# A change to a kernel

A Trainium2 kernel in raw Bass. Each change is traced through the code before it is run; then its result is given, and at the end why.

## The inputs

From the reference program:

~~~python
D_MODEL = 1024
BATCH = 1
SEQ = 2048
DEPTH = 1
DEC_BATCH = 1
DEC_SEQ = 32
PAST_LEN = 512
CHUNK = 64
MIX_WIDTH = D_MODEL
POOL_WIDTH = MIX_WIDTH // 2
POOL_WINDOWS = (2, 4, 8, 16)
POOL_GROUPS = len(POOL_WINDOWS)
POOL_GROUP_WIDTH = POOL_WIDTH // POOL_GROUPS
POOL_HIST = max(POOL_WINDOWS) - 1
SB_WIDTH = MIX_WIDTH - POOL_WIDTH
SB_HEAD_DIM = 64
SB_HEADS = SB_WIDTH // SB_HEAD_DIM
SB_SCALE = 1.0 / math.sqrt(SB_HEAD_DIM)
QBLOCK = 128
D_FF = int(math.ceil(8 * D_MODEL / 3 / 256)) * 256
DEEPNORM_ALPHA = (2 * DEPTH) ** 0.25
DEEPNORM_BETA = (8 * DEPTH) ** -0.25
LN_EPS = 1e-5
kernel_name = "pool_stickbreak_hybrid_stream_step"
_drawn_inputs = setup_inputs
def setup_inputs(seed: int = 0) -> dict:
    key = jax.random.key(seed)
    kk = jax.random.split(key, 20)
    f32 = jnp.float32
    nrm = lambda k, shape: jax.random.normal(k, shape, f32)
    v_col = jnp.concatenate([jnp.ones((POOL_WIDTH + 2 * SB_WIDTH,), f32),
                             jnp.full((SB_WIDTH,), DEEPNORM_BETA, f32)])
    return {
        "x_prompt": nrm(kk[0], (BATCH, SEQ, D_MODEL)),
        "x_sample": nrm(kk[1], (DEC_BATCH, DEC_SEQ, D_MODEL)),
        "cache_k": nrm(kk[2], (DEPTH, DEC_BATCH, PAST_LEN, SB_HEADS, SB_HEAD_DIM)),
        "cache_v": DEEPNORM_BETA * nrm(kk[3], (DEPTH, DEC_BATCH, PAST_LEN, SB_HEADS, SB_HEAD_DIM)),
        "state_pool": nrm(kk[4], (DEPTH, DEC_BATCH, POOL_HIST, POOL_WIDTH)),
        "c_prompt": nrm(kk[5], (BATCH, D_MODEL)),
        "c_sample": nrm(kk[6], (DEC_BATCH, D_MODEL)),
        "w_ada": 0.5 * D_MODEL ** -0.5 * nrm(kk[7], (DEPTH, D_MODEL, 6 * D_MODEL)),
        "b_ada": 0.02 * nrm(kk[8], (DEPTH, 6 * D_MODEL)),
        "w_in": D_MODEL ** -0.5 * nrm(kk[9], (DEPTH, D_MODEL, POOL_WIDTH + 3 * SB_WIDTH)) * v_col,
        "w_pool": POOL_GROUP_WIDTH ** -0.5 * nrm(kk[10], (DEPTH, POOL_GROUPS, POOL_GROUP_WIDTH, POOL_GROUP_WIDTH)),
        "pool_scale": 1.0 + 0.1 * nrm(kk[11], (DEPTH, POOL_WIDTH)),
        "w_o": DEEPNORM_BETA * MIX_WIDTH ** -0.5 * nrm(kk[12], (DEPTH, MIX_WIDTH, D_MODEL)),
        "ln1_g": 1.0 + 0.02 * nrm(kk[13], (DEPTH, D_MODEL)),
        "ln1_b": 0.02 * nrm(kk[14], (DEPTH, D_MODEL)),
        "w_gu": D_MODEL ** -0.5 * nrm(kk[15], (DEPTH, D_MODEL, 2 * D_FF)),
        "w_down": DEEPNORM_BETA * D_FF ** -0.5 * nrm(kk[16], (DEPTH, D_FF, D_MODEL)),
        "ln2_g": 1.0 + 0.02 * nrm(kk[17], (DEPTH, D_MODEL)),
        "ln2_b": 0.02 * nrm(kk[18], (DEPTH, D_MODEL)),
    }
def setup_inputs(seed=0):
    import zlib
    import numpy as np
    out = dict(_drawn_inputs(seed))
    spreads = {}
    factors = {'cache_k': 8.0,
     'cache_v': 7.297,
     'state_pool': 4.718,
     'pool_scale': 5.304,
     'ln1_g': 20.531,
     'ln1_b': 21.55,
     'ln2_g': 23.292,
     'ln2_b': 23.719,
     'w_gu': 3.612,
     'w_down': 3.615}
    for name, (base, spread) in spreads.items():
        noise = np.random.default_rng([zlib.crc32(name.encode()), seed]).standard_normal(out[name].shape)
        drawn = base * np.exp(spread * noise) if base else spread * noise
        out[name] = __import__('jax').numpy.asarray(drawn.astype(out[name].dtype))
    for name, factor in factors.items():
        out[name] = (out[name] * factor).astype(out[name].dtype)
    return out
~~~

## The kernel

This version passes the check below. Parts that the changes do not touch are left out, as marked.

~~~python
import concourse.bass as bass
from concourse import mybir
from contextlib import ExitStack
f32 = mybir.dt.float32
f16 = mybir.dt.float16
bf16 = mybir.dt.bfloat16
i32 = mybir.dt.int32
ALU = mybir.AluOpType
ACT = mybir.ActivationFunctionType
AX = mybir.AxisListType
RMAX = bass.bass_isa.ReduceOp.max
P = 128
D = 1024
KD = D // P
SEQ = 2048
NT = SEQ // P
TS = 32
TOK = SEQ + TS
PAST = 512
# ... lines 20 to 22 left out
HD = 64
NH = SBW // HD
NPAIR = NH // 2
FF = 2816
NF = FF // P
BLK = 512
# ... lines 29 to 35 left out
def encoder_step(nc, x_prompt, x_sample, cache_k, cache_v, state_pool, c_prompt, c_sample,
# ... lines 37 to 41 left out
    with ctx:
        def sb(name, shape, dt):
            return ctx.enter_context(nc.sbuf_tensor(name, shape, dt))
        def sem(name):
            return ctx.enter_context(nc.semaphore(name))
# ... lines 47 to 54 left out
        ident = sb("ident", [P, P], f32)
        ident_b = sb("ident_b", [P, P], bf16)
        mask_b = sb("mask_b", [P, P], bf16)
        ln2_rows = sb("ln2_rows", [P, 2, D], f32)
        mod_t = sb("mod_t", [P, 6, KD, 2], f32)
        col = sb("col", [P, 88], f32)
        small = sb("small", [P, 112], f32)
# ... lines 62 to 65 left out
        hidden_t = sb("hidden_t", [P, KD, 2, TOK], f16)
        WORK = 33400
        work = sb("work", [P, WORK], f32)
        ps = ctx.enter_context(nc.psum_tensor("ps", [P, 8, 512], f32))
        def w32(at, n):
            assert at + n <= WORK, (at, n)
            return work[:, at:at + n]
        def w16(at, n):
            assert at + n // 2 <= WORK, (at, n)
            return work[:, at:at + n // 2].bitcast(f16)
        C_NEGHALF, C_SH, C_FH, C_SH2, C_FH2 = 0, 1, 2, 3, 4
        C_SGU, C_SWD, C_SWO, C_SMIX = 5, 6, 7, 8
        C_FGU, C_FWD, C_FWO, C_FMIX, C_SHID, C_FHID = 9, 10, 11, 12, 13, 14
        C_F1, C_F2, C_FWOMIX, C_FDOWN = 15, 16, 17, 18
        C_W = 20
        C_EPS = 19
        C_PSCALE = 24
        C_BOUND = 28
        C_POOLMAX = 36
        C_VMAX = 40
        C_TS, C_TF = 64, 72
        C_ZNOW = 61
        C_SPARE = 63
        C_Z = 80
        C_INV = 46
        def c1(i, n=1):
            return col[:, i:i + n]
# ... lines 93 to 108 left out
        B_S = [w32(12352, UW), w32(14464, UW)]
# ... lines 110 to 122 left out
        C_POOL = w32(16400, TOK)
# ... lines 124 to 130 stand in the diff
        C_VN = w32(23856, 512)
        C_SST = w32(24368, 128)
# ... lines 133 to 135 left out
        C_CKT = w32(28720, 2048).rearrange("p (h t) -> p h t", h=4)
        C_SP = [w32(30768, 548), w32(31316, 548)]
        C_SA = [w32(31864, 544), w32(32408, 544)]
# ... lines 139 to 151 left out
        E_HID = w16(0, NF * 2 * 768).rearrange("p (j h t) -> p j h t", j=NF, h=2)
# ... lines 153 to 155 left out
        E_STAT = [w32(22400 + 16 * i, 16) for i in range(3)]
# ... lines 157 to 170 stand in the diff
                 for at in (24624, 25648, 26672, 27696, 22576, 23600, 28720, 29744, 30768)]
# ... lines 172 to 178 left out
        misc_in, ln_in = sem("misc_in"), sem("ln_in")
# ... lines 180 to 207 left out
        z_mm, sg_set, be_set, scan_set, prod_set = (sem("z_mm"), sem("sg_set"), sem("be_set"),
                                                    sem("scan_set"), sem("prod_set"))
# ... lines 210 to 218 stand in the diff
        dx_in = [sem("dx_in0"), sem("dx_in1")]
        d_mm, d_mo, d_res, d_aggr1, d_rstd1 = sem("d_mm"), sem("d_mo"), sem("d_res"), sem("d_aggr1"), sem("d_rstd1")
        d_x1, d_aggr2, d_rstd2, d_xhat = sem("d_x1"), sem("d_aggr2"), sem("d_rstd2"), sem("d_xhat")
        x1_stored = [sem("x1_stored0"), sem("x1_stored1")]
        d_tr, d_full, d_hi, d_lo = sem("d_tr"), sem("d_full"), sem("d_hi"), sem("d_lo")
        gu_raw, gu_hi, gu_lo = [sem("gu_raw0"), sem("gu_raw1")], sem("gu_hi"), sem("gu_lo")
        gu_mm, sig_set, hid_set, hid_hi, hid_lo = sem("gu_mm"), sem("sig_set"), sem("hid_set"), sem("hid_hi"), sem("hid_lo")
        wd_raw = [sem(f"wd_raw{i}") for i in range(3)]
        wd_hi, wd_lo, dn_mm = sem("wd_hi"), sem("wd_lo"), sem("dn_mm")
        t_sum, tok_sum, c_set, add_set = sem("t_sum"), sem("tok_sum"), sem("c_set"), sem("add_set")
# ... lines 229 to 234 left out
            def done(self, ins):
                ins.then_inc(self.sem, 1)
                self.n += 1
            def wait(self):
                if self.reg is None:
                    self.eng.wait_ge(self.sem, self.n)
                else:
                    self.eng.wait_ge(self.sem, (self.reg - self.lo) * self.per + self.n)
# ... lines 243 to 254 left out
        NU = len(UNITS)
        NTILE = 4 * NU * NH
# ... lines 257 to 273 left out
        HID_AT = (0, 2 * NF, 4 * NF, 6 * NF)
# ... lines 275 to 281 left out
        PASSES = [((0, 3), (1, 0), (2, 1)), ((3, 2), (4, 3), (5, 1)), ((6, 3), (7, 0), (8, 1)),
# ... lines 283 to 289 stand in the diff
            return gu_raw[m == 1 or m and m % 2 == 0], 32 * ((m + m % 2) // 2 + 1 - m % 2 if m != 1 else 1)
# ... lines 291 to 294 left out
        def stored_n(m):
# ... lines 296 to 306 stand in the diff
        GS_STEPS = [steps_from(first_slab(grp)) for grp in range(3)]
        GS_MM = [{key: at + 1 for at, key in enumerate(steps)} for steps in GS_STEPS]
# ... lines 309 to 311 left out
# ... lines 312 to 318 stand in the diff
            return E_BLKS[grp][half][0] - E_BLKS[grp][0][0]
# ... lines 320 to 373 left out
        def _(sp):
# ... lines 375 to 635 left out
            for grp in range(3):
# ... lines 637 to 654 left out
                first, second = PASSES[2 * grp], PASSES[2 * grp + 1]
                if grp == 0:
                    sp.wait_ge(gu_mm, MM_AT[1])
                    for n in range(3):
                        x1_in(n)
                    sp.dma_start(ln2_rows[:, 0, :], ln2_g[0:1, :].partition_broadcast(P)).then_inc(ln_in, 16)
                    sp.dma_start(ln2_rows[:, 1, :], ln2_b[0:1, :].partition_broadcast(P)).then_inc(ln_in, 16)
                    for g in range(NF):
# ... lines 663 to 691 left out
        def _(pool):
# ... lines 693 to 698 left out
            own.done(pool.affine_select(out=mask_b[:, :], in_=mask_b[:, :], compare_op=ALU.is_ge, fill=0.0,
# ... lines 700 to 705 stand in the diff
            own.done(pool.memset(c1(C_EPS), EPS))
            own.wait()
# ... lines 708 to 730 left out
            def product(m):
# ... lines 732 to 735 left out
                if kc == b:
# ... lines 737 to 739 left out
                    own.wait()
# ... lines 741 to 765 stand in the diff
# ... lines 766 to 771 left out
            def weight_sums(m, pair):
# ... lines 773 to 782 left out
                else:
# ... lines 784 to 786 left out
                    pool.tensor_tensor(sum_home(m, 3), b21, sum_home(m, 1), ALU.subtract).then_inc(t_sum, 1)
# ... lines 788 to 793 stand in the diff
# ... lines 794 to 797 left out
            def lo_hid(grp, j, blk):
                cols, n = blk_cols(grp, blk), blk_width(grp, blk)
                pool.wait_ge(hid_hi, hid_n(grp, j, blk))
                pool.tensor_tensor(E_HID[:, j, 1, cols:cols + n], E_H[:, 0:n], E_HID[:, j, 0, cols:cols + n],
# ... lines 802 to 848 stand in the diff
# ... lines 849 to 853 left out
                def pool_step(out, a, b, op):
                    own.done(pool.tensor_tensor(out, a, b, op))
                    own.wait()
                def split(q, k, full):
                    k0, at = token_sum(q)
                    hi, lo = [hidden_t[:, k0 + k, hl, at:at + n] for hl in range(2)]
                    own.done(pool.tensor_copy(hi, full))
                    own.wait()
                    return pool.tensor_tensor(lo, full, hi, ALU.subtract)
# ... lines 863 to 880 left out
            for grp in range(3):
                for j in range(NF):
# ... lines 883 to 908 stand in the diff
# ... lines 909 to 926 left out
        def _(act):
# ... lines 928 to 1091 left out
            def pool_high(g, q):
# ... lines 1093 to 1095 left out
                else:
                    at = slice(SEQ, TOK)
                act.activation(hidden_t[:, g, 0, at], C_POOL[:, at], ACT.Identity, scale=c1(C_SMIX)).then_inc(pool_hi, 1)
# ... lines 1099 to 1105 stand in the diff
            plus(0)
# ... lines 1107 to 1110 left out
            for m in range(NTILE + 9):
# ... lines 1112 to 1121 left out
                if NTILE - 3 <= m < NTILE + 5:
                    wo_high(m - NTILE + 3)
# ... lines 1124 to 1130 stand in the diff
            def tile_d(t, s, first=False, rows=P, group=0):
                act.wait_ge(d_tr, t + 1)
# ... lines 1133 to 1143 left out
            def sum_split(m, pair):
                if m == 0 and pair == 0:
# ... lines 1146 to 1151 stand in the diff
                for i in range(2 * pair, 2 * pair + 2):
# ... lines 1153 to 1158 stand in the diff
                if m > 1:
                    act.wait_ge(hid_set, m - 1)
# ... lines 1161 to 1165 left out
            def copy1(grp, j):
                n = half_width(grp)
                act.wait_ge(gu_mm, product_n(grp, 1, j))
                if j >= first_slab(grp) + 2:
                    act.wait_ge(hid_set, half_n(grp, 0, j - 2))
                elif grp == 0:
# ... lines 1172 to 1190 stand in the diff
                if j > first_slab(grp):
                    act.wait_ge(hid_set, half_n(grp, 1, j - 1))
                elif grp:
                    act.wait_ge(e_res, 6 * grp)
                act.activation(E_SIG2[:, 0:n], E_C1[j % 2][:, 0:n], ACT.Sigmoid, scale=c1(C_F1)).then_inc(sig_set, 1)
            def sigmoid2(grp, j):
# ... lines 1197 to 1203 stand in the diff
                if (grp, half, j) == (0, 1, NF - 3):
                    act.wait_ge(gu_lo, std_n(NF - 2))
# ... lines 1206 to 1212 stand in the diff
                    act.wait_ge(wd_lo, g - 2)
# ... lines 1214 to 1234 left out
            def load_split(g):
# ... lines 1236 to 1243 left out
                        act.wait_ge(wd_lo, NF)
# ... lines 1245 to 1251 stand in the diff
                    tile_d(15, 1, False, P, 0)
                else:
                    gu_split(j + 1, (j + 1) % 2, 2 * j)
                hidden(0, j, 0)
# ... lines 1256 to 1272 stand in the diff
                    gu_split(j + 1, (j + 1) % 2, product_n(0, 3, j - 1) if j > CUT else 2 * CUT)
# ... lines 1274 to 1326 left out
        def _(v):
            own = Steps(v, dve)
            def step(ins):
                own.done(ins)
                own.wait()
# ... lines 1332 to 1583 left out
            def head_out(blk):
# ... lines 1585 to 1593 stand in the diff
                    at = slice(BLK * q, BLK * (q + 1))
# ... lines 1595 to 1626 left out
            for m in range(NTILE + 10):
# ... lines 1628 to 1647 left out
                if m == FIN_SPREAD + 12:
# ... lines 1649 to 1665 stand in the diff
                v.wait_ge(so_mm, 1)
# ... lines 1667 to 1717 left out
            def sum_low(m, pair):
                for i in range(2 * pair, 2 * pair + 2):
                    v.wait_ge(gu_hi, sum_n(m, i))
# ... lines 1721 to 1751 stand in the diff
# ... lines 1752 to 1770 left out
            def hidden(grp, j, blk):
# ... lines 1772 to 1778 left out
                v.scalar_tensor_tensor(E_H[:, 0:n], up, c1(C_F2), E_T[:, 0:n],
                                       ALU.mult, ALU.mult).then_inc(hid_set, 1)
            def gate1(grp, j):
# ... lines 1782 to 1788 stand in the diff
                v.wait_ge(sig_set, HID_AT[grp] + 2 * j + 1)
                own.done(v.scalar_tensor_tensor(E_C1[j % 2][:, 0:n], E_C1[j % 2][:, 0:n], c1(C_F1), E_SIG2[:, 0:n],
                                                ALU.mult, ALU.mult))
            def up2(grp, j):
# ... lines 1793 to 1803 stand in the diff
                v.scalar_tensor_tensor(E_C3[:, 0:n], E_C3[:, 0:n], c1(C_F2), E_SIG2[:, 0:n],
                                       ALU.mult, ALU.mult).then_inc(hid_set, 1)
            def hidden1(grp, j):
# ... lines 1807 to 1814 stand in the diff
                home = E_DHL[slab_home(g)]
                v.scalar_tensor_tensor(home[:, 1, :], draw_home(g), c1(C_SWD), home[:, 0, :],
# ... lines 1817 to 1850 left out
            for grp in range(3):
                g0 = 2 * NF * grp
                for j in range(NF):
# ... lines 1854 to 1884 stand in the diff
# ... lines 1885 to 1932 left out
        def _(pe):
# ... lines 1934 to 2093 left out
            def weigh(k):
# ... lines 2095 to 2105 left out
                pe.matmul(ps[r:r + HD, 6 + b % 2, j0:BLK], C_V[e][:, 4 * kc + kt, :], C_AT[k % 4][:, j0:BLK],
                          start=(kc == b and kt < 2), stop=(kc == 0 and kt >= 2),
                          skip_group_check=True).then_inc(av_mm, 1)
            def first_mix(k):
# ... lines 2110 to 2116 stand in the diff
                        mm = pe.matmul(ps[:, n, :], hidden_t[:, k, xh, tile_cols(0)], D_WO[k][:, wh, 512 * n:512 * (n + 1)],
# ... lines 2118 to 2145 left out
            first_mix(7)
# ... lines 2147 to 2158 stand in the diff
                    h = 4 * g + i
                    r = slice(HD * (h % 2), HD * (h % 2) + HD)
                    o = slice(TS * i, TS * i + TS)
# ... lines 2162 to 2176 stand in the diff
                    g, i, hp = h // 4, h % 4, h // 2
# ... lines 2178 to 2190 left out
            def turn(t, s, src, ready, done, bank0, free, rows=P):
                pe.wait_ge(ready, t + 1)
                pe.wait_ge(free, t) if t else pe.wait_ge(gate_set, 1)
                for k in range(KD):
                    mm = pe.transpose(ps[:, bank0 + k // 4, (k % 4) * P:(k % 4) * P + rows],
# ... lines 2196 to 2202 stand in the diff
                    for k in range(KD):
# ... lines 2204 to 2250 left out
            bank_free = [(d_mo, NT - 1), (d_mo, NT), (d_full, NT + 1), (d_mo, NT + 1)]
# ... lines 2252 to 2257 stand in the diff
                pe.wait_ge(gu_lo, std_n(n))
                for blk, (at, width) in enumerate(E_BLKS[grp]):
                    free_banks(blk, (hid_set, hid_n(grp, j, blk)))
                    for w in range(2):
                        for k in range(KD):
                            for wh, xh in TERMS:
                                mm = pe.matmul(ps[:, 2 * blk + w, 0:width], E_GHL[s][:, wh, w, k, :],
                                               hidden_t[:, k, xh, at:at + width],
# ... lines 2266 to 2276 stand in the diff
                elif grp == 0 and q in (5, 6, 7, 4):
# ... lines 2278 to 2290 left out
                if q in (1, 2, 5) and j < first + 2:
# ... lines 2292 to 2301 stand in the diff
                    for wh, xh in TERMS:
# ... lines 2303 to 2355 left out
            for grp in range(3):
# ... lines 2357 to 2359 left out
                elif grp == 1:
                    pe.wait_ge(d_hi, NT + 1)
                    pe.wait_ge(d_lo, NT + 1)
# ... lines 2363 to 2373 stand in the diff
# ... lines 2374 to 2393 left out
~~~

## The check

Each version is built for the chip and then run in the instruction-level simulator with its race detector on. The run must end, and the outputs must be finite and agree with the reference within bounds. A version can fail by a data race, a semaphore race, a deadlock, NaN or inf, wrong values, a read of memory that it has not written, or a refusal by the build. The simulator fills memory that was never written with NaN and refuses most reads of bytes that still belong to an earlier tile. The race detector takes semaphore waits and drains, with what follows from them, as order. Queue order serves between TensorE's matmuls and transposes, except in the row-tile case below; on another engine it does not order a compute instruction's write after an earlier compute instruction's read, whatever the distance. It also counts as data races, when nothing orders them, two engines on one PSUM bank and 32-partition quadrant, reads included; two matmuls from different row tiles of one tiling mode into one bank and quadrant; and two Pool instructions in which different Q7 cores both read or both write the same 16 partitions, the cores being counted from each operand's start partition. A wait on an engine's compute instruction covers its earlier compute instructions. Most reads of SBUF or PSUM bytes last written under another tensor's name are refused, padding included.

## Change 1, to the kernel above

~~~diff
--- before.py
+++ after.py
@@ -124,7 +124,7 @@
         C_ADA = w32(18480, 2048).rearrange("p (k n) -> p k n", k=KD)
         C_V = [w32(22576 + D * e, D).rearrange("p (i c) -> p i c", c=HD) for e in range(2)]
         C_AT = [w32(28720 + 512 * i, 512) for i in range(4)]
-        C_ST = [w32(30768, 512), w32(31280, 512)]
+        C_ST = [w32(at, 512) for at in (20528, 21040, 30768, 31280)]
         C_OLOW = w32(31792, 512)
         C_QS = w32(23600, 128).rearrange("p (h t) -> p h t", h=4)
         C_KS = w32(23728, 128).rearrange("p (h t) -> p h t", h=4)
@@ -157,14 +157,14 @@
         E_GRAW = [w32(22576, 2048), w32(14848, 2048), w32(28720, 2048)]
         E_GHL = [w16(24624 + 2048 * s, 4096).rearrange("p (h w k n) -> p h w k n", h=2, w=2, k=KD) for s in range(2)]
         E_TSUM = [w32(30768, 512), w32(31280, 512)]
-        E_THL = [w16(at, 4096).rearrange("p (q h n) -> p q h n", q=4, h=2) for at in (28720, 19968)]
+        E_THL = [w16(at, 4096).rearrange("p (q h n) -> p q h n", q=4, h=2) for at in (28720, 19968, 11776)]
         E_S = {1: w16(16896, 3072).rearrange("p (k h t) -> p k h t", k=4, h=2),
                2: w16(18432, 3072).rearrange("p (k h t) -> p k h t", k=4, h=2),
                3: ln2_rows.rearrange("p b n -> p (b n)")[:, 0:1536].bitcast(f16).rearrange("p (k h t) -> p k h t", k=4, h=2)}
-        E_SF = [w32(7680 + 384 * i, 384) for i in range(6)]
-        E_S4 = [w32(9984 + 384 * k, 384) for k in range(4)]
+        E_PLUS, E_MINUS = w16(33328, P), w16(22448, P)
+        E_C2 = [w32(32176, 384), ln2_rows[:, 1, 512:896]]
         E_GS = [w16(24624 + 3584 * s, 7168).rearrange("p (q h k n) -> p q h k n", q=7, h=2, k=4) for s in range(2)]
-        E_C1, E_C2, E_C3 = [w32(22016, 384), w32(31792, 384)], w32(32176, 384), w32(32560, 384)
+        E_C1, E_C3 = [w32(22016, 384), w32(31792, 384)], w32(32560, 384)
         E_SIG2 = w32(32944, 384)
         E_SUM = [w32(22576 + 384 * i, 384) for i in range(3)]
         E_DHL = [w16(at, 2048).rearrange("p (h n) -> p h n", h=2)
@@ -210,9 +210,9 @@
         at_mm, at_act, at_dve, av_mm = sem("at_mm"), sem("at_act"), sem("at_dve"), sem("av_mm")
         o_scaled, o_split = sem("o_scaled"), sem("o_split")
         smp_in = sem("smp_in")
-        ck_mm, ck_set, sz_mm, ssig, sprod, sat_mm, sat_set, so_mm, so_split = (
-            sem("ck_mm"), sem("ck_set"), sem("sz_mm"), sem("ssig"), sem("sprod"), sem("sat_mm"),
-            sem("sat_set"), sem("so_mm"), sem("so_split"))
+        smp_mm, smp_set, ssig, sat_set, so_mm, so_split = (
+            sem("smp_mm"), sem("smp_set"), sem("ssig"), sem("sat_set"), sem("so_mm"), sem("so_split"))
+        s_mm, s_hi, s_lo = sem("s_mm"), sem("s_hi"), sem("s_lo")
         gate_mm, gate_set = sem("gate_mm"), sem("gate_set")
         wo_raw = sem("wo_raw")
         wo_hi, wo_lo = sem("wo_hi"), sem("wo_lo")
@@ -283,7 +283,7 @@
                   ((9, 2), (10, 3), (11, 1)), ((12, 3), (13, 0), (14, 1)), ((15, 2), (16, 3))]
         GS_AT = {1: 0, 2: 1, 6: 2, 5: 3, 7: 4, 4: 5, 3: 6}
         T_AT = (1, 0, 2, 3)
-        CUT = 6
+        CUT = 3
         def graw_home(m):
             return E_GRAW[(0, 2)[m] if m < 2 else 1 - m % 2]
         def raw_in(m):
@@ -296,11 +296,15 @@
             return 64 * (m + 1)
         ALL_STORED = 64 * NF
         def thl_home(m):
-            return E_THL[m % 2 if m else 1]
+            return E_THL[m % 2 if m > 1 else m + 1]
         def sum_home(m, i):
             return E_TSUM[i] if i < 2 else graw_home(m)[:, 512 * (4 - i):512 * (5 - i)]
         def first_slab(grp):
             return 0 if grp else CUT
+        def bank_of(grp, j):
+            return 3 * ((j - first_slab(grp)) % 2)
+        def second(grp, j):
+            return E_C2[0 if grp else j % 2]
         def steps_from(first):
             return [(1, first)] + [(q, j + (q == 1)) for j in range(first, NF) for q in (2, 6, 5, 7, 1, 4, 3)
                                    if (q, j) != (1, NF - 1)]
@@ -312,7 +316,7 @@
         def copy_n(grp, c, j):
             return 3 * (NF * grp + j - CUT) + c
         def add_n(grp, a, j):
-            return 2 + 2 * (NF * grp + j - CUT) + a
+            return 2 * (NF * grp + j - CUT) + a
         def half_n(grp, half, j):
             return HID_AT[grp] + 2 * j + 2 - half
         def half_cols(grp, half):
@@ -700,6 +704,7 @@
                                         base=0, pattern=[[1, P]], channel_multiplier=-1))
             own.wait()
             own.done(pool.tensor_copy(ident_b[:, :], ident[:, :]))
+            own.done(pool.tensor_copy(E_PLUS, ident[:, :]))
             for t in range(HIST):
                 own.done(pool.memset(c1(C_INV + t), 1.0 / (t + 1)))
             own.done(pool.memset(c1(C_NEGHALF), -0.5))
@@ -741,25 +746,21 @@
                 pool.wait_ge(scan_set, m + 1)
                 pool.tensor_tensor(a[:, 0:n], a[:, 0:n], PRJ[:, j, BLK * kc + 1:BLK * kc + n + 1],
                                    ALU.mult).then_inc(prod_set, 1)
-            def head_split(blk, issued):
+            def pair_split(blk, issued):
                 h, b = blk // 4, blk % 4
-                if h % 2:
-                    pool.wait_ge(prod_set, issued)
-                r = slice(HD * (h % 2), HD * (h % 2) + HD)
-                st = C_ST[b % 2][r, :]
-                dst = [hidden_t[r, 4 + h // 2, half, BLK * b:BLK * (b + 1)] for half in range(2)]
+                dst = [hidden_t[:, 4 + h // 2, half, BLK * b:BLK * (b + 1)] for half in range(2)]
+                pool.wait_ge(prod_set, issued)
                 pool.wait_ge(o_scaled, blk + 1)
-                own.done(pool.tensor_copy(dst[0], st))
+                own.done(pool.tensor_copy(dst[0], C_ST[b]))
                 own.wait()
-                pool.tensor_tensor(dst[1], st, dst[0], ALU.subtract).then_inc(o_split, 1)
-                if h % 2:
-                    pool.wait_ge(o_split, blk + 1)
+                pool.tensor_tensor(dst[1], C_ST[b], dst[0], ALU.subtract).then_inc(o_split, 1)
             blk = 0
             for m in range(NTILE + 12):
                 if m < NTILE:
                     product(m)
                 if m >= 11 and ends_block(m - 11):
-                    head_split(blk, min(m + 1, NTILE))
+                    if blk // 4 % 2:
+                        pair_split(blk, min(m + 1, NTILE))
                     blk += 1
             def rstd_d(ready, done, n, s):
                 pool.wait_ge(ready, n)
@@ -788,6 +789,7 @@
             for t in range(NT + 1):
                 rstd_d(d_aggr1, d_rstd1, t + 1, t % 2)
                 if t >= 2:
+                    pool.wait_ge(d_x1, t + 1)
                     lo_d(t - 2, t % 2)
                 rstd_d(d_aggr2, d_rstd2, t + 1, t % 2)
             pool.wait_ge(so_split, 1)
@@ -802,47 +804,10 @@
                                    ALU.subtract).then_inc(hid_lo, 1)
             def lo_half(grp, j, half):
                 cols, n = half_cols(grp, half), half_width(grp)
-                full = (E_C2, E_C3)[half][:, 0:n]
+                full = (second(grp, j), E_C3)[half][:, 0:n]
                 pool.wait_ge(hid_hi, half_n(grp, half, j))
                 pool.tensor_tensor(E_HID[:, j, 1, cols:cols + n], full, E_HID[:, j, 0, cols:cols + n],
                                    ALU.subtract).then_inc(hid_lo, 1)
-            def part0(k, side, hl):
-                return hidden_t[:, k, hl, 384 * side:384 * side + 384]
-            def first_sums(k, part):
-                x, s1, s2 = E_SF[0:3]
-                def pool_step(out, a, b, op):
-                    own.done(pool.tensor_tensor(out, a, b, op))
-                    own.wait()
-                def split(q, full):
-                    own.done(pool.tensor_copy(E_S[q][:, k, 0, :], full))
-                    own.wait()
-                    own.done(pool.tensor_tensor(E_S[q][:, k, 1, :], full, E_S[q][:, k, 0, :], ALU.subtract))
-                    own.wait()
-                if part == 0:
-                    pool_step(x, part0(k, 1, 0), part0(k, 1, 1), ALU.add)
-                    pool_step(s1, part0(4 + k, 1, 0), part0(4 + k, 1, 1), ALU.add)
-                    pool_step(s1, x, s1, ALU.add)
-                    split(1, s1)
-                elif part == 1:
-                    pool_step(s2, part0(k, 0, 0), part0(k, 0, 1), ALU.add)
-                    pool_step(x, s2, x, ALU.subtract)
-                    split(3, x)
-                elif part == 2:
-                    pool_step(s2, s1, s2, ALU.subtract)
-                    split(2, s2)
-                else:
-                    pool_step(s1, part0(4 + k, 0, 0), part0(4 + k, 0, 1), ALU.add)
-                    pool_step(E_S4[k], s1, s2, ALU.subtract)
-            def first_turned():
-                pool.wait_ge(d_hi, NT + 1)
-                pool.wait_ge(d_mm, NT + 1)
-                pool.wait_ge(d_xhat, NT + 1)
-                pool.wait_ge(x1_stored[0], 144)
-                pool.wait_ge(x1_stored[1], 128)
-            def last_sum(k):
-                own.done(pool.tensor_copy(part0(k, 1, 0), E_S4[k]))
-                own.wait()
-                own.done(pool.tensor_tensor(part0(k, 1, 1), E_S4[k], part0(k, 1, 0), ALU.subtract))
             def rstd_e(n):
                 pool.wait_ge(e_aggr, n + 1)
                 rstd(E_STAT[n % 3]).then_inc(e_rstd, 1)
@@ -883,26 +848,13 @@
                     if grp == 0 and j < CUT:
                         if j:
                             weight_sums(j + 1, 0)
-                        if 1 <= j <= 4:
-                            if j == 1:
-                                first_turned()
-                            first_sums((j - 1) // 2, 2 * (j - 1) % 4)
                         lo_hid(grp, j, 0)
                         if j:
                             weight_sums(j + 1, 1)
-                        if 1 <= j <= 4:
-                            first_sums((j - 1) // 2, 2 * (j - 1) % 4 + 1)
                         lo_hid(grp, j, 1)
                         if j == 0:
                             weight_sums(1, 0)
                             weight_sums(1, 1)
-                        if j == CUT - 1:
-                            pool.memset(c1(C_SPARE), 0.0).then_inc(tok_sum, 1)
-                            pool.wait_ge(gu_mm, 2 * CUT)
-                            last_sum(0)
-                            last_sum(1)
-                            own.wait()
-                            pool.memset(c1(C_SPARE), 0.0).then_inc(tok_sum, 1)
                     elif grp == 0:
                         if j > CUT:
                             lo_half(0, j - 1, 1)
@@ -1099,7 +1051,9 @@
             def wo_high(k):
                 act.wait_ge(wo_raw, 16 * KD)
                 act.wait_ge(fin_set, 1)
-                if k >= 2:
+                if k < 2:
+                    act.wait_ge(o_split, 14)
+                else:
                     act.wait_ge(wo_lo, k - 1)
                 act.activation(D_WO[k][:, 0, :], D_RAW[k], ACT.Identity, scale=c1(C_SWO)).then_inc(wo_hi, 1)
             act.wait_ge(wm_done, len(MAXIMA))
@@ -1124,7 +1078,7 @@
                 if h < NH and h % 2 == 0 and 21 <= at < 31 and at % 2 == 1:
                     pool_high(h // 2, (at - 21) // 2)
             def sample_sigmoids(g):
-                act.wait_ge(sz_mm, g + 1)
+                act.wait_ge(smp_mm, g + 5)
                 for dst, sc in ((C_SP[g], -SCALE), (C_SA[g], SCALE)):
                     act.activation(dst[:, 0:PAST], ps[:, 6, 0:PAST], ACT.Sigmoid, scale=sc).then_inc(ssig, 1)
                     act.activation(dst[:, PAST:PAST + TS], ps[:, 7, 0:TS], ACT.Sigmoid, scale=sc).then_inc(ssig, 1)
@@ -1146,6 +1100,9 @@
                     act.wait_ge(d_mm, NT + 1)
                     act.wait_ge(d_x1, NT + 1)
                 elif m == 1 and pair == 0:
+                    act.wait_ge(x1_stored[0], 144)
+                    act.wait_ge(x1_stored[1], 128)
+                elif m == 3 and pair == 0:
                     act.wait_ge(gs_stored, stored_n(0))
                 elif m == 2 and pair == 0:
                     act.wait_ge(gu_lo, sum_n(1, 3))
@@ -1153,6 +1110,14 @@
                     act.wait_ge(t_sum, 4 * m + 1 + i)
                     act.activation(thl_home(m)[:, T_AT[i], 0, :], sum_home(m, i), ACT.Identity,
                                    scale=c1(C_SGU)).then_inc(gu_hi, 1)
+            def token_high(step):
+                if step == 3:
+                    act.wait_ge(gu_mm, 2 * CUT)
+                for k in range(4):
+                    act.wait_ge(s_mm, 4 * step + k + 1)
+                    home = hidden_t[:, k, 0, 384:768] if step == 3 else E_S[(3, 1, 2)[step]][:, k, 0, :]
+                    act.activation(home, ps[:, 4 + k, 0:384], ACT.Identity,
+                                   scale=(1.0, -1.0, -1.0, 1.0)[step]).then_inc(s_hi, 1)
             def hidden(grp, j, blk):
                 m, n, cols = hid_n(grp, j, blk), blk_width(grp, blk), blk_cols(grp, blk)
                 act.wait_ge(gu_mm, m)
@@ -1172,19 +1137,21 @@
                     act.wait_ge(hid_lo, 2 * CUT)
                 elif j == 1:
                     act.wait_ge(e_res, 6 * grp)
-                act.activation(E_C1[j % 2][:, 0:n], ps[:, 3 * (j % 2), 0:n], ACT.Identity).then_inc(c_set, 1)
+                act.activation(E_C1[j % 2][:, 0:n], ps[:, bank_of(grp, j), 0:n], ACT.Identity).then_inc(c_set, 1)
             def copy2(grp, j):
                 n = half_width(grp)
                 act.wait_ge(gu_mm, product_n(grp, 6, j))
-                if j > first_slab(grp):
+                if grp == 0 and j > CUT + 1:
+                    act.wait_ge(hid_lo, half_n(grp, 0, j - 2))
+                elif grp and j:
                     act.wait_ge(hid_lo, half_n(grp, 0, j - 1))
-                act.activation(E_C2[:, 0:n], ps[:, 3 * (j % 2), 0:n], ACT.Identity).then_inc(c_set, 1)
+                act.activation(second(grp, j)[:, 0:n], ps[:, bank_of(grp, j), 0:n], ACT.Identity).then_inc(c_set, 1)
             def copy3(grp, j):
                 n = half_width(grp)
                 act.wait_ge(gu_mm, product_n(grp, 7, j))
                 if j > first_slab(grp):
                     act.wait_ge(hid_lo, half_n(grp, 1, j - 1))
-                act.activation(E_C3[:, 0:n], ps[:, 3 * (j % 2), 0:n], ACT.Identity).then_inc(c_set, 1)
+                act.activation(E_C3[:, 0:n], ps[:, bank_of(grp, j), 0:n], ACT.Identity).then_inc(c_set, 1)
             def sigmoid1(grp, j):
                 n = half_width(grp)
                 act.wait_ge(add_set, add_n(grp, 1, j))
@@ -1197,7 +1164,7 @@
                 n = half_width(grp)
                 act.wait_ge(gu_mm, product_n(grp, 4, j))
                 act.wait_ge(add_set, add_n(grp, 2, j))
-                act.activation(E_SIG2[:, 0:n], ps[:, 3 * (j % 2), 0:n], ACT.Sigmoid, scale=c1(C_F1)).then_inc(sig_set, 1)
+                act.activation(E_SIG2[:, 0:n], ps[:, bank_of(grp, j), 0:n], ACT.Sigmoid, scale=c1(C_F1)).then_inc(sig_set, 1)
             def high_half(grp, j, half):
                 n, cols = half_width(grp), half_cols(grp, half)
                 act.wait_ge(hid_set, half_n(grp, half, j))
@@ -1206,7 +1173,7 @@
                     act.wait_ge(t_sum, 4 * (NF - 2) + 1)
                 if (grp, half, j) == (0, 1, NF - 2):
                     act.wait_ge(gu_lo, sum_n(NF - 2, 3))
-                act.activation(E_HID[:, j, 0, cols:cols + n], (E_C2, E_C3)[half][:, 0:n],
+                act.activation(E_HID[:, j, 0, cols:cols + n], (second(grp, j), E_C3)[half][:, 0:n],
                                ACT.Identity).then_inc(hid_hi, 1)
             def load_dn(g):
                 if g >= 3:
@@ -1245,7 +1212,7 @@
                 if l >= 2 * NF - 2:
                     act.wait_ge(dn_mm, slab_used(g - 7))
                     if grp < 2:
-                        act.wait_ge(tok_sum, grp + 3)
+                        act.wait_ge(tok_sum, grp + 1)
                 act.dma_start(E_DHL[slab_home(g)], dn_dram[g % NF]).then_inc(DN_IN[g][0], 16)
             for j in range(CUT):
                 if j == 0:
@@ -1256,17 +1223,22 @@
                 if j == 0:
                     tile_d(16, 0, False, TS, 1)
                     sum_split(0, 0)
+                    act.activation(E_MINUS, ident[:, :], ACT.Identity, scale=-1.0).then_inc(s_hi, 1)
                 else:
+                    if j in (1, 2):
+                        token_high(2 * j - 2)
                     sum_split(j + 1, 0)
                 hidden(0, j, 1)
                 if j == 0:
                     sum_split(0, 1)
                     sum_split(1, 0)
                     sum_split(1, 1)
-                    act.wait_ge(x1_stored[0], 144)
-                    act.wait_ge(x1_stored[1], 128)
                 else:
+                    if j == 1:
+                        token_high(1)
                     sum_split(j + 1, 1)
+                    if j == 2:
+                        token_high(3)
             copy1(0, CUT)
             for j in range(CUT, NF):
                 if j + 1 < NF:
@@ -1585,9 +1557,9 @@
                 h, b = blk // 4, blk % 4
                 r = slice(HD * (h % 2), HD * (h % 2) + HD)
                 v.wait_ge(o_low, blk + 1)
-                if blk >= 2:
-                    v.wait_ge(o_split, blk - 1)
-                v.tensor_tensor(C_ST[b % 2][r, :], ps[0:HD, 6 + b % 2, :], C_OLOW[0:HD, :], ALU.add).then_inc(o_scaled, 1)
+                if h >= 2:
+                    v.wait_ge(o_split, 4 * (h // 2) + b - 3)
+                v.tensor_tensor(C_ST[b][r, :], ps[0:HD, 6 + b % 2, :], C_OLOW[0:HD, :], ALU.add).then_inc(o_scaled, 1)
             def pool_low(g, q):
                 v.wait_ge(pool_hi, 5 * g + q + 1)
                 if q < 4:
@@ -1649,17 +1621,17 @@
                     fin_products()
             W1 = PAST + TS
             def keys_turned(hp):
-                v.wait_ge(ck_mm, hp + 1)
-                v.tensor_copy(C_CKT[:, hp, :], ps[:, 6 + hp % 2, :]).then_inc(ck_set, 1)
+                v.wait_ge(smp_mm, hp + 1)
+                v.tensor_copy(C_CKT[:, hp, :], ps[:, 6 + hp % 2, :]).then_inc(smp_set, 1)
             def sample_weights(g):
                 step(v.memset(C_SP[g][:, W1:W1 + 1], 1.0))
                 v.wait_ge(ssig, 4 * (g + 1) + 1)
                 row = C_SP[g][:, W1 - 1::-1]
                 step(v.tensor_tensor_scan(row, row, row, 1.0, ALU.mult, ALU.bypass))
                 v.tensor_tensor(C_SA[g][:, 0:W1], C_SA[g][:, 0:W1], C_SP[g][:, 1:W1 + 1],
-                                ALU.mult).then_inc(sprod, 1)
+                                ALU.mult).then_inc(smp_set, 1)
             def sample_turned(g):
-                v.wait_ge(sat_mm, g + 1)
+                v.wait_ge(smp_mm, g + 7)
                 v.tensor_copy(C_SAT[g][:, 0:512], ps[:, 6, :]).then_inc(sat_set, 1)
                 v.tensor_copy(C_SAT[g][0:TS, 512:640], ps[0:TS, 7, 0:P]).then_inc(sat_set, 1)
             def sample_out():
@@ -1721,31 +1693,18 @@
                     home = thl_home(m)[:, T_AT[i]]
                     v.scalar_tensor_tensor(home[:, 1, :], sum_home(m, i), c1(C_SGU), home[:, 0, :],
                                            ALU.mult, ALU.subtract).then_inc(gu_lo, 1)
-            def part0(k, side, hl):
-                return hidden_t[:, k, hl, 384 * side:384 * side + 384]
-            def first_sums(k, part):
-                x, s1, s2 = E_SF[3:6]
-                def split(q, full):
-                    step(v.tensor_copy(E_S[q][:, k, 0, :], full))
-                    step(v.tensor_tensor(E_S[q][:, k, 1, :], full, E_S[q][:, k, 0, :], ALU.subtract))
-                if part == 0:
-                    step(v.tensor_tensor(x, part0(k, 1, 0), part0(k, 1, 1), ALU.add))
-                    step(v.tensor_tensor(s1, part0(4 + k, 1, 0), part0(4 + k, 1, 1), ALU.add))
-                    step(v.tensor_tensor(s1, x, s1, ALU.add))
-                    split(1, s1)
-                elif part == 1:
-                    step(v.tensor_tensor(s2, part0(k, 0, 0), part0(k, 0, 1), ALU.add))
-                    step(v.tensor_tensor(x, s2, x, ALU.subtract))
-                    split(3, x)
-                elif part == 2:
-                    step(v.tensor_tensor(s2, s1, s2, ALU.subtract))
-                    split(2, s2)
-                else:
-                    step(v.tensor_tensor(s1, part0(4 + k, 0, 0), part0(4 + k, 0, 1), ALU.add))
-                    step(v.tensor_tensor(E_S4[k], s1, s2, ALU.subtract))
-            def last_sum(k):
-                step(v.tensor_copy(part0(k, 1, 0), E_S4[k]))
-                step(v.tensor_tensor(part0(k, 1, 1), E_S4[k], part0(k, 1, 0), ALU.subtract))
+            def token_low(step):
+                for k in range(4):
+                    v.wait_ge(s_hi, 4 * step + k + 2)
+                    if step == 3:
+                        hi, lo = [hidden_t[:, k, half, 384:768] for half in range(2)]
+                    else:
+                        hi, lo = [E_S[(3, 1, 2)[step]][:, k, half, :] for half in range(2)]
+                    if step in (0, 3):
+                        v.tensor_tensor(lo, ps[:, 4 + k, 0:384], hi, ALU.subtract).then_inc(s_lo, 1)
+                    else:
+                        v.scalar_tensor_tensor(lo, ps[:, 4 + k, 0:384], -1.0, hi,
+                                               ALU.mult, ALU.subtract).then_inc(s_lo, 1)
             gate_rows(0, 4)
             v.wait_ge(gate_set, 1)
             for t in range(NT + 1):
@@ -1782,7 +1741,7 @@
                 n = half_width(grp)
                 v.wait_ge(gu_mm, product_n(grp, 2, j))
                 v.wait_ge(c_set, copy_n(grp, 1, j))
-                v.tensor_tensor(E_C1[j % 2][:, 0:n], ps[:, 3 * (j % 2) + 1, 0:n], E_C1[j % 2][:, 0:n],
+                v.tensor_tensor(E_C1[j % 2][:, 0:n], ps[:, bank_of(grp, j) + 1, 0:n], E_C1[j % 2][:, 0:n],
                                 ALU.add).then_inc(add_set, 1)
             def gated1(grp, j):
                 n = half_width(grp)
@@ -1793,11 +1752,11 @@
                 n = half_width(grp)
                 v.wait_ge(gu_mm, product_n(grp, 5, j))
                 v.wait_ge(c_set, copy_n(grp, 3, j))
-                v.tensor_tensor(E_C3[:, 0:n], ps[:, 3 * (j % 2) + 2, 0:n], E_C3[:, 0:n], ALU.add).then_inc(add_set, 1)
+                v.tensor_tensor(E_C3[:, 0:n], ps[:, bank_of(grp, j) + 2, 0:n], E_C3[:, 0:n], ALU.add).then_inc(add_set, 1)
             def hidden2(grp, j):
                 n = half_width(grp)
                 v.wait_ge(sig_set, HID_AT[grp] + 2 * j + 2)
-                own.done(v.scalar_tensor_tensor(E_SIG2[:, 0:n], ps[:, 3 * (j % 2), 0:n], c1(C_F1), E_SIG2[:, 0:n],
+                own.done(v.scalar_tensor_tensor(E_SIG2[:, 0:n], ps[:, bank_of(grp, j), 0:n], c1(C_F1), E_SIG2[:, 0:n],
                                                 ALU.mult, ALU.mult))
                 own.wait()
                 v.wait_ge(add_set, add_n(grp, 2, j))
@@ -1807,8 +1766,9 @@
                 n = half_width(grp)
                 v.wait_ge(gu_mm, product_n(grp, 3, j))
                 v.wait_ge(c_set, copy_n(grp, 2, j))
-                step(v.tensor_tensor(E_C2[:, 0:n], ps[:, 3 * (j % 2) + 2, 0:n], E_C2[:, 0:n], ALU.add))
-                v.scalar_tensor_tensor(E_C2[:, 0:n], E_C2[:, 0:n], c1(C_F2), E_C1[j % 2][:, 0:n],
+                c2 = second(grp, j)[:, 0:n]
+                step(v.tensor_tensor(c2, ps[:, bank_of(grp, j) + 2, 0:n], c2, ALU.add))
+                v.scalar_tensor_tensor(c2, c2, c1(C_F2), E_C1[j % 2][:, 0:n],
                                        ALU.mult, ALU.mult).then_inc(hid_set, 1)
             def dn_low(g):
                 v.wait_ge(wd_hi, g + 1)
@@ -1854,31 +1814,22 @@
                     if grp == 0 and j < CUT:
                         if j:
                             gu_low(j + 1, (j + 1) % 2)
-                        if 1 <= j <= 4:
-                            if j == 1:
-                                v.wait_ge(d_lo, NT + 1)
-                                v.wait_ge(d_mm, NT + 1)
-                                v.wait_ge(d_tr, NT + 1)
-                                v.wait_ge(x1_stored[0], 144)
-                                v.wait_ge(x1_stored[1], 128)
-                            first_sums(2 + (j - 1) // 2, 2 * (j - 1) % 4)
                         hidden(0, j, 0)
+                        if j in (1, 2):
+                            token_low(2 * j - 2)
                         sum_low(j + 1 if j else 0, 0)
-                        if 1 <= j <= 4:
-                            first_sums(2 + (j - 1) // 2, 2 * (j - 1) % 4 + 1)
                         hidden(0, j, 1)
+                        if j == 1:
+                            token_low(1)
                         sum_low(j + 1 if j else 0, 1)
+                        if j == 2:
+                            token_low(3)
                         if j == 0:
                             sum_low(1, 0)
                             sum_low(1, 1)
                             for s in range(3):
                                 own.done(v.memset(E_STAT[s], 1.0))
                             own.wait()
-                        if j == CUT - 1:
-                            v.memset(small[:, 64:65], 0.0).then_inc(add_set, 1)
-                            last_sum(2)
-                            last_sum(3)
-                            v.memset(small[:, 64:65], 0.0).then_inc(add_set, 1)
                         continue
                     if grp == 0:
                         gate1(0, j)
@@ -2110,7 +2061,7 @@
                 pe.wait_ge(wo_hi, k + 1)
                 pe.wait_ge(wo_lo, k + 1)
                 if k == 0:
-                    pe.wait_ge(o_split, 29)
+                    pe.wait_ge(o_split, 13)
                     pe.wait_ge(scan_set, NTILE - 2)
                 for n in range(2):
                     for xh, wh in TERMS:
@@ -2147,12 +2098,12 @@
             def keys_turn(hp):
                 pe.wait_ge(smp_in, 80)
                 if hp >= 2:
-                    pe.wait_ge(ck_set, hp - 1)
+                    pe.wait_ge(smp_set, hp - 1)
                 for i in range(4):
                     mm = pe.transpose(ps[:, 6 + hp % 2, i * P:(i + 1) * P], C_CK[:, i, hp * P:(hp + 1) * P], ident[:, :])
-                mm.then_inc(ck_mm, 1)
+                mm.then_inc(smp_mm, 1)
             def sample_scores(g):
-                pe.wait_ge(ck_set, 4)
+                pe.wait_ge(smp_set, 4)
                 if g:
                     pe.wait_ge(ssig, 5)
                 for i in range(4):
@@ -2162,15 +2113,15 @@
                     pe.matmul(ps[o, 6, 0:PAST], C_QS[r, h // 2, :], C_CKT[r, h // 2, :], start=True, stop=True)
                     pe.matmul(ps[o, 7, 0:TS], C_QS[r, h // 2, :], C_KS[r, h // 2, :], start=True, stop=False)
                     mm = pe.matmul(ps[o, 7, 0:TS], ident_b[0:TS, 0:TS], mask_b[0:TS, 0:TS], start=False, stop=True)
-                mm.then_inc(sz_mm, 1)
+                mm.then_inc(smp_mm, 1)
             def sample_turn(g):
                 pe.wait_ge(ssig, 9)
-                pe.wait_ge(sprod, g + 1)
+                pe.wait_ge(smp_set, g + 5)
                 if g:
                     pe.wait_ge(sat_set, 2)
                 for i in range(4):
                     pe.transpose(ps[:, 6, i * P:(i + 1) * P], C_SA[g][:, i * P:(i + 1) * P], ident[:, :])
-                pe.transpose(ps[0:TS, 7, 0:P], C_SA[g][:, PAST:PAST + TS], ident[:, :]).then_inc(sat_mm, 1)
+                pe.transpose(ps[0:TS, 7, 0:P], C_SA[g][:, PAST:PAST + TS], ident[:, :]).then_inc(smp_mm, 1)
             def sample_weigh():
                 pe.wait_ge(sat_set, 4)
                 for h in range(NH):
@@ -2196,7 +2147,7 @@
                                       src[s][0:rows, k * P:(k + 1) * P], ident[0:rows, 0:rows])
                 mm.then_inc(done, 1)
             def mix_out(t, s):
-                pe.wait_ge(o_split, min(29 + t // 4, 32))
+                pe.wait_ge(o_split, min(13 + t // 4, 16))
                 if t >= 2:
                     pe.wait_ge(d_mo, t - 1)
                 for n in range(2):
@@ -2252,6 +2203,24 @@
             def free_banks(slot, after):
                 pe.wait_ge(*bank_free[slot])
                 bank_free[slot] = after
+            def token_sum0(step):
+                def quadrant(k0, k, half, side):
+                    return hidden_t[:, k0 + k, half, 384 * side:384 * side + 384]
+                parts = {0: ((E_PLUS, 0, 0), (E_MINUS, 0, 1)), 1: ((E_MINUS, 0, 1), (E_MINUS, 4, 1)),
+                         2: ((E_PLUS, 0, 0),), 3: ((E_PLUS, 4, 0),)}[step]
+                for k in range(4):
+                    if step == 0 and k == 0:
+                        pe.wait_ge(s_hi, 1)
+                        pe.wait_ge(*bank_free[2])
+                        pe.wait_ge(*bank_free[3])
+                    elif step:
+                        pe.wait_ge(s_lo, 4 * step + k - 3)
+                    for i, (unit, k0, side) in enumerate(parts):
+                        for half in range(2):
+                            mm = pe.matmul(ps[:, 4 + k, 0:384], unit, quadrant(k0, k, half, side),
+                                           start=(step < 2 and (i, half) == (0, 0)),
+                                           stop=(i == len(parts) - 1 and half == 1), skip_group_check=True)
+                    mm.then_inc(s_mm, 1)
             def gate_up(grp, j):
                 n, s = NF * grp + j, j % 2
                 pe.wait_ge(gu_hi, std_n(n))
@@ -2266,11 +2235,13 @@
                                                start=(k == 0 and (wh, xh) == (0, 0)),
                                                stop=(k == KD - 1 and (wh, xh) == TERMS[-1]))
                     mm.then_inc(gu_mm, 1)
+                    if j in (1, 2):
+                        token_sum0(2 * j - 2 + blk)
                     if grp == 0 and j == 0:
                         turn(15 + blk, 1 - blk, D_XH, d_xhat, d_tr, 4, d_full, P if blk == 0 else TS)
             def product(grp, q, j):
                 n, c0, first = half_width(grp), E_BLKS[grp][0][0], first_slab(grp)
-                bank = 3 * (j % 2) + {1: 0, 6: 0, 7: 0, 4: 0, 2: 1, 5: 2, 3: 2}[q]
+                bank = bank_of(grp, j) + {1: 0, 6: 0, 7: 0, 4: 0, 2: 1, 5: 2, 3: 2}[q]
                 if grp == 0 and q == 1:
                     pe.wait_ge(gu_hi, std_n(j))
                     pe.wait_ge(gu_lo, std_n(j))
@@ -2292,10 +2263,9 @@
                     pe.wait_ge(*bank_free[bank // 2])
                 if j == first and q in (6, 3):
                     if grp == 0:
-                        pe.wait_ge(tok_sum, 1 if q == 6 else 2)
-                        pe.wait_ge(add_set, 1 if q == 6 else 2)
+                        pe.wait_ge(s_lo, 12 if q == 6 else 16)
                     else:
-                        pe.wait_ge(tok_sum, grp + 2)
+                        pe.wait_ge(tok_sum, grp)
                 k0, at = {1: (0, c0), 2: (4, c0), 4: (4, c0 + n), 5: token_sum(1), 6: token_sum(2),
                           7: token_sum(3), 3: token_sum(4)}[q]
                 for k in range(4):
@@ -2363,11 +2333,17 @@
                 if grp == 0:
                     for j in range(CUT):
                         gate_up(grp, j)
+                    bank_free[2] = bank_free[3] = (s_lo, 16)
                 for q, j in GS_STEPS[grp]:
                     product(grp, q, j)
-                bank_free[0] = (hid_set, half_n(grp, 1, NF - 2))
-                bank_free[1] = (hid_set, half_n(grp, 1, NF - 1))
-                bank_free[2] = (hid_set, half_n(grp, 0, NF - 1))
+                if bank_of(grp, NF - 1):
+                    bank_free[0] = (hid_set, half_n(grp, 1, NF - 2))
+                    bank_free[1] = (hid_set, half_n(grp, 1, NF - 1))
+                    bank_free[2] = (hid_set, half_n(grp, 0, NF - 1))
+                else:
+                    bank_free[0] = (hid_set, half_n(grp, 1, NF - 1))
+                    bank_free[1] = (hid_set, half_n(grp, 0, NF - 1))
+                    bank_free[2] = (hid_set, half_n(grp, 0, NF - 2))
                 for p in (2 * grp, 2 * grp + 1):
                     down(p)
     return nc
~~~

### Trace

1. Hunks in order.
- C_ST: four homes, 20528, 21040, 30768, 31280. E_THL: third home 11776. E_SF and E_S4 removed. New E_PLUS 33328, E_MINUS 22448. E_C2 becomes two homes, the second being `ln2_rows[:, 1, 512:896]`.
- Semaphores: smp_mm and smp_set merge five; s_mm, s_hi, s_lo are new.
- CUT 6 to 3; thl_home, bank_of, second; add_n loses its 2.
- Pool: writes E_PLUS; pair_split replaces head_split; first_sums and last_sum are removed; lo_half uses second.
- ACT: wo_high waits o_split; token_high; copies with new banks and waits; tok_sum counts drop by 2.
- DVE: C_ST[b], the sample semaphores, token_low, second, bank_of.
- PE: o_split 13 and up, sample semaphores, token_sum0 in banks 4 to 7, bank_of, s_lo waits, bank_free at the group's end.

2. Head outputs. DVE writes C_ST[b] rows for head h; for h >= 2 it waits o_split `4 * (h // 2) + b - 3`. h=2,b=0 waits 1; h=7,b=3 waits 12, the split of pair 2, b=3. pair_split runs only for odd h and waits `o_scaled, blk + 1`, which covers the even head's half. There are 16 splits. mix_out waits min(13 + t//4, 16): t=0 needs pair 3, b=0, which is split 13; t=12 needs 16. wo_high waits 14 at m = NTILE-3. If the blocks of a head grow with b, Pool passes block (7,1) well before that, so no cycle shows. Which buffers D_WO overlies is in left-out lines.

3. Sample counts. smp_mm: keys 1 to 4, scores 5 and 6 (`g + 5`), turns 7 and 8 (`g + 7`). smp_set: keys 1 to 4, products 5 and 6 (`g + 5`). All increments of one semaphore come from one engine. Turn 0 before scores 1 would break this, but sample_turn waits ssig 9, which needs the second scores. Call order is left out; the counts agree with it.

4. Is the token algebra right? Step 0 puts (k, side 0) - (k, side 1) in banks 4+k, and scale 1 gives E_S[3]. Step 1 starts afresh with -(k,1)-(4+k,1); scale -1 gives s1 in E_S[1]. Step 2 adds (k,0) with no start, so the bank holds (k,0)-s1, negated for E_S[2]. Step 3 adds (4+k,0), which is the old S4. The low part is `-ps - hi` in steps 1 and 2 and `ps - hi` in steps 0 and 3. These equal the removed formulas. Step 1's start set the has_written bits of columns 0:384, so steps 2 and 3 accumulate, as the Trainium skill's PSUM page states.

5. Token handshakes. E_MINUS makes s_hi 1, so DVE waits 4*step+k+2: step 0,k=0 waits 2; step 3,k=3 waits 17, the total. ACT waits s_mm 4*step+k+1, last 16. PE waits s_lo 4*step+k-3: step 1,k=0 waits 1; step 3,k=3 waits 12. Thus each bank is rewritten only after both readers. At j=1 the order on ACT and DVE is hidden blk 0, token 0, hidden blk 1, token 1, matching PE; no cycle. token_high(3) overwrites hidden_t 384:768 after gu_mm 6 = 2*CUT, when all slabs 0 to 2 have been read, and s_mm 13 covers the earlier token matmuls. Unit f16 operands pair legally with f16 hidden_t.

6. Banks of products. First j=3 uses 0,1,2; j=4 uses 3,4,5; last j=21 has 18 even, so 0,1,2, and j=20 holds 3,4,5. In the else branch slot 0 (0,1) waits half 1 of 21, slot 1 (2,3) waits half 0 of 21, slot 2 (4,5) waits half 0 of 20. Bank 0's last reader is hidden2 (half 1), bank 2's is hidden1 (half 0). These close. Groups 1 and 2 end at bank 3 and take the old form. s_lo 16 frees banks 4 to 7 after the tokens.

7. Space. E_PLUS is 33328..33392, just after E_SIG2's end at 33328 and below 33400. E_MINUS is 22448..22512, after E_STAT's end 22448 and before 22576. E_C2[1] is flat columns 1536..1920 of ln2_rows, beyond E_S[3]'s 0:1536. E_THL[2] 11776..13824 lies under E_HID slabs 15 to 17, which are written much later; its store's waits are partly left out, but m=1 is stored early.

8. Is the second E_C2 home reused safely within group 0? copy2(j) for j > 4 waits hid_lo half_n(0,0,j-2), the last reader of that parity. j=3 and j=4 are first uses. That much closes.

9. Who else writes ln2_rows? SP, in group 0: `sp.wait_ge(gu_mm, MM_AT[1])`, three x1_in, then `sp.dma_start(ln2_rows[:, 1, :], ln2_b[0:1, :].partition_broadcast(P))`. The whole row 1 is written, columns 512:896 included. The wait counts TensorE products only. In the old code it was enough: only E_S[3], read by product 7, lived in these rows.

10. Last trip of group 0, j=21: 21 % 2 = 1, so second(0, 21) is ln2_rows[:, 1, 512:896]. The step order is (2,6,5,7,1,4,3), with q=1 dropped for the last j, so product 3 of slab 21 is the last gu_mm of the group. hidden1(0,21) starts with `v.wait_ge(gu_mm, product_n(grp, 3, j))`: that same last product. Only then does it read and write c2 twice, after which ACT's high_half reads it and Pool's lo_half reads it. If MM_AT[1] is the group's end, as its use before x1_in suggests (definition left out), SP's DMA is released by the same increment as hidden1. A smaller count would release it earlier still.

11. Could something close it? The printed SP lines hold no wait on hid_set, hid_hi or hid_lo between the gu_mm wait and the DMA. x1_in's body is left out; for its first three loads a wait that covers these reads and writes, such as one on hid_lo, would be needed to save this. ln_in orders only later readers. Nothing printed orders the DMA against DVE's writes or the ACT and Pool reads. In the old layout E_C2 lay at 32176, away from any such DMA.

12. Other counts. Removed add_set memsets match add_n without the 2. Removed tok_sum increments (two) match `grp + 1` and `grp`. The local name `second` in SP shadows the new function only there, where no call is printed.

13. Weighing: arithmetic, token handshakes, banks and merged counters hold. The fault is the ln2_b broadcast DMA into row 1 against E_C2[1] of slab 21, unordered whichever lands first. The race detector should report it before any output comparison; without it, the last slab's hidden values or ln2_b could be damaged. The remaining doubt is a wait hidden in x1_in or MM_AT. The forecast is a data race.

Verdict before the run: it fails with a data race (chance of passing: 17 in 100).

### Result

The version failed with a data race.

~~~text
RaceCondition: Single-core race (core 0)
WRITE(ln2_rows) without proper synchronization with prior op READ(ln2_rows) which is Activation instruction #1302, but this WRITE is only synchronized with Activation instructions through #1296. The current op is SDMA packets on HWDGE queue of SP (qSPDynamicHW) engines 0,1,2,3,4,5,6,7,8,9,10,11,12,13,14,15 (#384 on engine 0).
Prior Instruction I-6660 : ACT Activation wait:S[hid_set]>=44 out=[dt.float16@work_set+32256:[[66800, 128], [1, 384]]] in=[dt.float32@ln2_rows_set+1536:[[2048, 128], [1, 384]], 0, 1, 0] func=ActivationFunctionType.Identity  update:S[hid_hi]++1
Current Instruction I-714 :  SP DMACopy out=[dt.float32@ln2_rows_set+1024:[[2048, 128], [1, 1024]]] in=[dt.float32@in_ln2_b_set:[[0, 128], [1, 1024]]] queue=qSPDynamicHW mode=Copy oob_is_err=True cce_op=AluOpType.bypass single_packet=False ant_dge_precooked=True  update:S[ln_in]+=16
~~~

## Trying a fix

Steps 9 to 11 found it. I-714 is SP's ln2_b load over all of row 1; I-6660 is ACT's high_half(0, 21, 0), waiting hid_set 44 and reading offset 1536, the new E_C2[1]. The load must wait for Pool's lo_half: hid_lo half_n(0, 0, NF - 1), 44.

~~~diff
--- before.py
+++ after.py
@@ -663,4 +663,5 @@
                         x1_in(n)
                     sp.dma_start(ln2_rows[:, 0, :], ln2_g[0:1, :].partition_broadcast(P)).then_inc(ln_in, 16)
+                    sp.wait_ge(hid_lo, half_n(0, 0, NF - 1))
                     sp.dma_start(ln2_rows[:, 1, :], ln2_b[0:1, :].partition_broadcast(P)).then_inc(ln_in, 16)
                     for g in range(NF):
~~~

Pool raises hid_lo to 44 after its own read; it waited for ACT's read, which waited for DVE's writes. All users of E_C2[1] therefore precede the load, and row 0 stays free to load earlier. The main risk is a deadlock if a left-out ACT, DVE or Pool step before that increment needs a later SP load. A hidden race or wrong count in groups 1 and 2 is the other. Both look less likely than a pass. Chance of passing: 77 in 100.

The patched version passed the check.

The pass confirms that the wait cures the race and that no left-out step needed a later SP load to reach 44. The `ln2_b` load, and what SP issues behind it, now wait for slab 21's last low half. All of the change stays. The simulator accepted groups 1 and 2 too; the patched version was not run on a chip. No other printed place needs the same wait.

## Why change 1 failed

The deciding rule is the check's own: a write must be ordered, by semaphore waits or drains and what follows from them, after an earlier read on another engine. A wait on `gu_mm` gives that for TensorE's reads. Before the change it was enough for `E_S[3]`, whose last readers are products, and `E_C2` lay in `work`. A chip is exposed too: the Trainium skill's DMA page leaves ordering to semaphores. Damage to slab 21 or to the `ln2_b` row is possible there; it was not run on a chip.

The trace in hindsight. The forecast was right. Steps 9 to 11 decided it, and the message names the ACT read among the accesses foreseen. Step 10 rested on the unprinted `MM_AT[1]` and step 11 on the body of `x1_in`; the message settles that no wait there covers #1302. Step 2's "well before that" rested on the left-out `UNITS` and `ends_block`. The patched version keeps that wait, the merged sample counters and the token handshakes, so these raise no complaint in the check. Step 7's partly unseen waits around `E_THL[2]` are likewise unchanged there.

To carry over. When a scratch buffer moves into memory that a later DMA refills, check that the DMA is ordered, by its own wait or through other engines' waits, after the buffer's last reads and writes on every engine, not only after the products whose operands lived there before.
